# A change to a kernel

A Trainium2 kernel in Tile. Each change is traced through the code before it is run; then its result is given, and at the end why.

## The inputs

From the reference program:

~~~python
D_MODEL = 1024
BATCH = 1
SEQ = 2048
DEPTH = 1
EXPAND = 2
D_MIX = EXPAND * D_MODEL
D_CONV = D_MIX // 2
D_LRU = D_MIX - D_CONV
N_CONV_HEADS = 8
N_LRU_HEADS = 16
LRU_HEAD_DIM = D_LRU // N_LRU_HEADS
SHORT_CONV_WIDTH = 3
LRU_CONV_WIDTH = 4
RG_LRU_C = 8.0
RMS_EPS = 1e-6
IN_COLS = 4 * D_CONV + 2 * D_LRU
kernel_name = "hymba_shortconv_rglru_hybrid"
_drawn_inputs = setup_inputs
def setup_inputs(seed: int = 0) -> dict:
    key = jax.random.key(seed)
    ks = jax.random.split(key, 16)
    f32 = jnp.float32
    x = jax.random.normal(ks[0], (BATCH, SEQ, D_MODEL), f32)
    ln_g = 1.0 + 0.02 * jax.random.normal(ks[1], (D_MODEL,), f32)
    w_in = jax.random.normal(ks[2], (D_MODEL, IN_COLS), f32) * D_MODEL ** -0.5
    conv_w = jax.random.normal(ks[3], (SHORT_CONV_WIDTH, D_CONV), f32) * SHORT_CONV_WIDTH ** -0.5
    lru_conv_w = jax.random.normal(ks[4], (LRU_CONV_WIDTH, D_LRU), f32) * LRU_CONV_WIDTH ** -0.5
    lru_conv_b = 0.02 * jax.random.normal(ks[5], (D_LRU,), f32)
    w_a = jax.random.normal(ks[6], (N_LRU_HEADS, LRU_HEAD_DIM, LRU_HEAD_DIM), f32) * LRU_HEAD_DIM ** -0.5
    b_a = 0.02 * jax.random.normal(ks[7], (D_LRU,), f32)
    w_i = jax.random.normal(ks[8], (N_LRU_HEADS, LRU_HEAD_DIM, LRU_HEAD_DIM), f32) * LRU_HEAD_DIM ** -0.5
    b_i = 0.02 * jax.random.normal(ks[9], (D_LRU,), f32)
    a_init = jax.random.uniform(ks[10], (D_LRU,), f32, minval=0.9, maxval=0.999)
    lam = jnp.log(a_init) - jnp.log1p(-a_init)
    conv_out_g = 1.0 + 0.02 * jax.random.normal(ks[11], (D_CONV,), f32)
    lru_out_g = 1.0 + 0.02 * jax.random.normal(ks[12], (D_LRU,), f32)
    w_out = jax.random.normal(ks[13], (D_MIX, D_MODEL), f32) * D_MIX ** -0.5
    final_g = 1.0 + 0.02 * jax.random.normal(ks[14], (D_MODEL,), f32)
    return {"x": x, "ln_g": ln_g, "w_in": w_in, "conv_w": conv_w,
            "lru_conv_w": lru_conv_w, "lru_conv_b": lru_conv_b,
            "w_a": w_a, "b_a": b_a, "w_i": w_i, "b_i": b_i, "lam": lam,
            "conv_out_g": conv_out_g, "lru_out_g": lru_out_g,
            "w_out": w_out, "final_g": final_g}
def setup_inputs(seed=0):
    import zlib
    import numpy as np
    out = dict(_drawn_inputs(seed))
    spreads = {}
    factors = {'ln_g': 2.87,
     'b_a': 8.0,
     'b_i': 8.0,
     'conv_out_g': 32.34,
     'lru_out_g': 32.691,
     'final_g': 8.26,
     'lru_conv_b': 3.058}
    for name, (base, spread) in spreads.items():
        noise = np.random.default_rng([zlib.crc32(name.encode()), seed]).standard_normal(out[name].shape)
        drawn = base * np.exp(spread * noise) if base else spread * noise
        out[name] = __import__('jax').numpy.asarray(drawn.astype(out[name].dtype))
    for name, factor in factors.items():
        out[name] = (out[name] * factor).astype(out[name].dtype)
    return out
~~~

## The kernel

This version passes the check below. Parts that the changes do not touch are left out, as marked.

~~~python
from contextlib import ExitStack
import numpy as np
import concourse.bass as bass
import concourse.bacc as bacc
import concourse.tile as tile
from concourse import mybir
from concourse.bass_utils import run_bass_kernel_spmd
from concourse.masks import make_identity
from concourse._compat import with_exitstack
F32 = mybir.dt.float32
F32R = mybir.dt.float32r
AF = mybir.ActivationFunctionType
ALU = mybir.AluOpType
P = 128
D = 1024
S = 2048
C = 512
NC = S // C
NB = C // P
KT = D // P
# ... lines 21 to 28 left out
def hymba_kernel(ctx: ExitStack, tc: tile.TileContext, x, xt, w_in, par, lamc, w_gate, w_out, final_g, out):
    nc = tc.nc
    tp_ = ctx.enter_context(tc.tile_pool(name="tset", bufs=1))
    sp = ctx.enter_context(tc.tile_pool(name="sset", bufs=7))
    rawp = ctx.enter_context(tc.tile_pool(name="rawp", bufs=8))
    work = ctx.enter_context(tc.tile_pool(name="work", bufs=1))
# ... lines 35 to 37 left out
    pss = ctx.enter_context(tc.tile_pool(name="pss", bufs=2, space=bass.MemoryType.PSUM))
# ... lines 39 to 49 left out
        return work.tile([P, n], dt, tag=tag, bufs=bufs, name=name)
# ... lines 51 to 83 left out
    def make_klam():
        w = [small.tile([P, KT], F32, tag=f"kl{j}", name="kl") for j in range(4)]
        neg, s, s2, acc = w
        nc.vector.tensor_scalar(out=neg, in0=lam, scalar1=-1.0, scalar2=None, op0=ALU.mult)
# ... lines 88 to 90 left out
        return lambda: klam_rest(neg, s, s2, acc)
    def klam_rest(neg, s, s2, acc):
        nc.vector.tensor_scalar(out=acc, in0=s, scalar1=2.0, scalar2=None, op0=ALU.add)
        nc.vector.reciprocal(out=acc, in_=acc)
        nc.vector.tensor_tensor(out=s, in0=s, in1=acc, op=ALU.mult)
        nc.vector.tensor_tensor(out=s2, in0=s, in1=s, op=ALU.mult)
        nc.vector.tensor_scalar(out=acc, in0=s2, scalar1=1.0 / 15, scalar2=1.0 / 13,
                                op0=ALU.mult, op1=ALU.add)
        for k in (11, 9, 7, 5, 3):
            nc.vector.tensor_tensor(out=acc, in0=acc, in1=s2, op=ALU.mult)
            nc.vector.tensor_scalar(out=acc, in0=acc, scalar1=1.0 / k, scalar2=None, op0=ALU.add)
        nc.vector.tensor_tensor(out=acc, in0=acc, in1=s2, op=ALU.mult)
        nc.vector.tensor_tensor(out=acc, in0=acc, in1=s, op=ALU.mult)
        nc.vector.tensor_tensor(out=acc, in0=acc, in1=s, op=ALU.add)
        nc.vector.tensor_scalar(out=neg, in0=neg, scalar1=0.0, scalar2=None, op0=ALU.max)
        nc.vector.scalar_tensor_tensor(out=acc, in0=acc, scalar=2.0, in1=neg,
                                       op0=ALU.mult, op1=ALU.add)
        nc.vector.tensor_scalar(out=nklam, in0=acc, scalar1=4.0, scalar2=None, op0=ALU.mult)
        nc.vector.tensor_scalar(out=klam, in0=acc, scalar1=-8.0, scalar2=None, op0=ALU.mult)
    due = []
    work_on = [None]
    def at(slots, *fs):
        if slots == 0:
            for f in fs:
                f()
        else:
            due.append([slots, fs])
# ... lines 118 to 129 left out
    def low(v, hl, eng=None):
        tt(hl[1], v, hl[0].bitcast(F32), ALU.subtract, eng)
    held = [None]
    def defer(f):
        if held[0] is None:
            f()
        else:
            held[0].append(f)
    def release():
        fs, held[0] = held[0] or (), None
        for f in fs:
            f()
    def s_tile(dst, i):
        t = sp.tile([P, 2, C], F32R, tag="s", name="s")
        dst[i] = (t[:, 0, :], t[:, 1, :])
        return t
    def s_plan(n, r, dst):
        a11, a12, a21, a22 = r
        t, tiles = {}, {}
        def add(i):
            if i == 2:
                t[2] = aux("s1")
                tt(t[2], a21, a22, ALU.add)
            elif i == 1:
                t[1] = aux("s2")
                tt(t[1], t[2], a11, ALU.subtract)
            elif i == 3:
                tt(a21, a11, a21, ALU.subtract)
            else:
                tt(t[1], a12, t[1], ALU.subtract)
        def val(i):
            return {0: a11, 1: t.get(1), 2: t.get(2), 3: a21, 4: a12, 5: t.get(1), 6: a22}[i]
        def hi(i):
            tiles[i] = s_tile(dst, i)
            nc.scalar.copy(dst[i][0], val(i))
        def lo(i, eng=None):
# ... lines 166 to 172 stand in the diff
                lambda: (defer(lambda: hi(3)), lo(1)),
                lambda: (hi(2), lo(3), add(5)),
# ... lines 175 to 181 stand in the diff
    def s_loads(src, dst, order=ORDER, at_=ORDER):
        def one(i, q):
            tile_ = s_tile(dst, i)
            nc.sync.dma_start(tile_.bitcast(F32), src[q])
        return [lambda: None] + [lambda i=i, q=q: one(i, q) for i, q in zip(order, at_)]
    home = {i: i for i in range(7)}
    def t_tile(i, j):
        hi = tp_.tile([P, C], F32R, tag=f"th{home[i]}{j}", name="th")
        lo = tp_.tile([P, C], F32R, tag=f"tl{home[i]}{j}", name="tl")
        return hi, lo
    class TPrep:
        def __init__(self, j, r, dst):
            self.j, self.r, self.dst, self.t = j, r, dst, {}
        def val(self, i):
            b11, b12, b21, b22 = (self.r.get(n) for n in range(4))
            return {0: b11, 1: self.t.get(1), 2: self.t.get(2), 3: b12, 4: b21, 5: b22,
                    6: self.t.get(1)}[i]
        def hi(self, i, v=None):
            self.dst[i, self.j] = hl = t_tile(i, self.j)
            nc.scalar.copy(hl[0], self.val(i) if v is None else v)
        def lo(self, i, eng=None, v=None):
            low(self.val(i) if v is None else v, self.dst[i, self.j], eng)
    steps = [(kind, 0, k) for k in range(KT) for kind in "lab"]
    steps += [(kind, 1, k) for kind, k in zip("lablab", (0, 1, 1, 1, 0, 0))]
    steps += [(kind, 1, k) for k in range(2, KT) for kind in "lab"]
    steps += [("o", 0, m) for m in range(KT)]
    steps += [("o", 1, m) for m in (2, 3, 4, 5, 6, 7, 0, 1)]
    X_LATE = (0, 1)
    cols = {"l": (GLX, GLG), "a": (GC, GX), "b": (GB, GG)}
    def set_of(n):
        kind, h, _ = steps[n]
        return h + (2 if kind == "o" else 0)
    def opens(n):
        return n > 0 and set_of(n) != set_of(n - 1)
    def load_z(h, m, zr, wait):
        r = [piece("raw") for _ in range(4)]
        fs = []
        for i in range(2):
# ... lines 220 to 232 left out
            for q in range(2):
# ... lines 234 to 239 left out
                elif q == 1:
                    norms(z2, (1 - h) * KT, KT)
                zq = zq.rearrange("p (k t) -> p k t", k=NB)
                fs.append(lambda zz=zz, zq=zq: tt(zz, zz, zq, ALU.mult))
# ... lines 244 to 247 left out
    def load_s(n, d=2):
        kind, h, k = steps[n]
        if kind == "o":
            return load_z(h, k, True, d)[0]
        r = [piece("raw") for _ in range(4)]
        r[1], r[2] = r[2], r[1]
        for i in range(2):
            for q in range(2):
                nc.sync.dma_start(r[2 * i + q], w_in[cols[kind][i] + k, q])
        return r
# ... lines 258 to 274 left out
    def jobs():
        tjobs = [(t, j) for t in (2, 3) for j in range(NB)]
        for ph, m in ((0, 0), (0, 1), (1, 2), (1, 3)):
# ... lines 278 to 301 left out
            def more():
                if b:
# ... lines 304 to 307 left out
                    at(1, lambda: [nc.sync.dma_start(to[n], v) for n, v in enumerate((b22, b11, b12, b21))])
# ... lines 309 to 316 left out
            else:
                items = [(n, v, nothing) for n, v in enumerate((a12, a22, a11, a21))]
            for n, (i, v, after) in enumerate(items):
# ... lines 320 to 325 left out
                nc.scalar.copy(t[:, 0:C], v)
# ... lines 327 to 346 left out
    class Change:
# ... lines 348 to 356 left out
        def cut(self, todo):
            for i, j in todo:
                if (i, j) not in self.dst:
                    self.dst[i, j] = t_tile(i, j)
                nc.scalar.copy(self.dst[i, j][0], self.r[i, j])
            for i, j in todo:
                low(self.r[i, j], self.dst[i, j])
# ... lines 364 to 402 left out
        def of_w(self, q):
# ... lines 404 to 410 left out
            if q in (6, 7, 9, 15):
                self.place((3, 1, 2, 6)[(6, 7, 9, 15).index(q)])
# ... lines 413 to 415 left out
        def place(self, i):
            for j in range(NB):
                th, tl = self.dst[i, j] = t_tile(i, j)
                self.r[i, j] = tl.bitcast(F32)
                nc.sync.dma_start(self.r[i, j], td[self.t, j][(1, 2, 3, 6).index(i)])
# ... lines 421 to 426 left out
    def norm_rows(b):
# ... lines 428 to 430 left out
        nc.scalar.activation(out=junk, in_=x0[b], func=AF.Square, accum_out=ss)
        nc.scalar.activation(out=rs, in_=ss, func=AF.Sqrt, scale=1.0 / D, bias=eps)
        nc.vector.reciprocal(out=rs, in_=rs)
        nc.vector.tensor_scalar(out=x0[b], in0=x0[b], scalar1=rs, scalar2=0.0, op0=ALU.mult, op1=ALU.add)
# ... lines 435 to 438 left out
        for _ in range(n):
            nc.tensor.transpose(spun[0][:, 0:P], ident, ident)
    def turn(c, kt, dst, act):
        pool, tag = ((pss, "s"), (psu, "u"))[act]
        tp = pool.tile([P, C], F32, tag=tag, name="tp")
        for b in range(NB):
            nc.tensor.transpose(tp[:, b * P:(b + 1) * P], x0[c * NB + b][:, kt * P:(kt + 1) * P], ident)
        g = pt[:, LN_G + kt:LN_G + kt + 1]
        if act:
            nc.scalar.activation(out=dst, in_=tp, func=AF.Copy, scale=g)
        else:
            nc.vector.tensor_scalar(out=dst, in0=tp, scalar1=g, scalar2=None, op0=ALU.mult)
    def second_half():
        rs, rst = [small.tile([P, R], F32, tag=f"rs{n}", name="rs4") for n in range(2)]
        nc.vector.memset(rs, 1.0)
        def rows(c, b, ss):
            t = wt("hl", "xrow", bufs=HL)
            r0 = ((2 + c) * NB + b) * P
            nc.sync.dma_start(t, x[r0:r0 + P, :])
            at(3, lambda: nc.scalar.activation(out=t, in_=t, func=AF.Square, accum_out=ss[:, b:b + 1]))
        def root(c, ss):
            def store():
                for q in range(P // R):
                    nc.sync.dma_start(rsx[c][:, q * R:(q + 1) * R], rst[q * R:q * R + NB, :])
            nc.scalar.activation(out=rs[:, 0:NB], in_=ss, func=AF.Sqrt, scale=1.0 / D, bias=eps)
            at(1, lambda: nc.vector.reciprocal(out=rs[:, 0:NB], in_=rs[:, 0:NB]))
            at(1, lambda: nc.vector.transpose(rst, rs))
            at(3, store)
        def cols(c, kt):
            t2 = wt("hl", "xcol", bufs=HL)
            rb, t = t2[:, 0:C], t2[:, C:2 * C]
            nc.sync.dma_start(rb.rearrange("p (b q) -> p b q", b=NB),
                              rsx[c].rearrange("(o b) p -> o b p", o=1).broadcast_to((P, NB, P)))
            nc.sync.dma_start(t, xt[kt * P:(kt + 1) * P, (2 + c) * C:(3 + c) * C])
            at(3, lambda: nc.vector.scalar_tensor_tensor(
# ... lines 474 to 480 stand in the diff
                at(free.pop(0) - 7, lambda c=c, b=b: rows(c, b, ss[c]))
            at(free[0] - 6, lambda c=c: root(c, ss[c]))
        for c in range(2):
            for kt in range(KT):
                at(free.pop(1) - 7, lambda c=c, kt=kt: cols(c, kt))
    normed = [False, False]
    sums, summed = [None], [0]
    def head_norms(h):
        sm_ = sums[0]
        rt, = hl_tile("rt")
        rh, rl = rt[:, 0:C], rt[:, C:2 * C]
        d = 2 if h else 0
        at(6 + d, lambda: hl_done(1))
        v = {}
        def split():
            nc.scalar.copy(rh, sm_)
            tt(rl, sm_, rh.bitcast(F32), ALU.subtract)
        def add():
            v["ps"] = pss.tile([P, C], F32, tag="s", name="norm_ps")[:NR, 0:KT * R]
            parts = [(n, q) for n in range(2) for q in (rh, rl)]
            for m, (n, q) in enumerate(parts):
                nc.tensor.matmul(v["ps"], sel[n], q[:, (1 - n) * KT * R:(2 - n) * KT * R],
                                 start=m == 0, stop=m == 3)
        def root():
            v["rs"] = aux("hn")[:NR, 0:KT * R]
            nc.vector.transpose(v["rs"], v["ps"])
            nc.scalar.activation(out=v["rs"], in_=v["rs"], func=AF.Sqrt, scale=inv_hd, bias=eps[:NR])
        def store():
            for w in range(3):
                k0 = (w + 1) % 3 * KT
                for q in range(4):
                    p0 = w * R + q * 8
                    nc.sync.dma_start(
                        rsd[h].rearrange("i b k t -> (i b) k t")[:, k0:k0 + KT, q * R:(q + 1) * R],
                        v["rs"][p0:p0 + 8].rearrange("p (k r) -> p k r", k=KT))
# ... lines 516 to 531 left out
    def finish(d0, h, kt, y, sil, gain, to=None):
        z = sil if to is None else to
        def f1():
            nc.vector.scalar_tensor_tensor(out=z, in0=y, scalar=gain, in1=sil,
                                           op0=ALU.mult, op1=ALU.mult)
# ... lines 537 to 542 left out
        at(d0 + 2, lambda: nc.scalar.activation(out=y, in_=y, func=AF.Square))
        at(d0 + 3, lambda: head_sums(h, kt, y))
    def silu(g, late=0, eng=None):
# ... lines 546 to 550 left out
        at(4 + late, lambda: tt(g, g, sg[0], ALU.mult, eng or nc.gpsimd))
    def load_gate_w(k):
# ... lines 553 to 556 left out
        def part():
            nc.gpsimd.tensor_scalar(out=bh, in0=bd, scalar1=1.0, scalar2=0.0, op0=ALU.mult, op1=ALU.add)
            nc.gpsimd.tensor_tensor(out=bl, in0=bd, in1=bh.bitcast(F32), op=ALU.subtract)
        at(3, part)
# ... lines 561 to 563 left out
    def lru(h, k, late=0, early=0):
        o1 = wt("o1", "xl", n=N2 + 4)
# ... lines 566 to 568 left out
        else:
            nc.scalar.copy(o1[:, 0:4], hx[:, k, :])
# ... lines 571 to 576 left out
        def cj(j):
            nc.vector.scalar_tensor_tensor(out=v["u"], in0=o1[:, 1 + j:1 + j + N2], scalar=lw[j],
                                           in1=v["u"], op0=ALU.mult, op1=ALU.add)
        def keep():
            if h == 0:
                nc.scalar.copy(hx[:, k, :], o1[:, N2:N2 + 4])
        def sth():
            v["st"] = st = hl_tile("st", 2)
            at(6, lambda: hl_done(2))
            for j, hi in enumerate((LO, HI)):
                nc.scalar.copy(st[j][hi], v["u"][hi])
        def stl():
            st = v["st"]
            for i in range(2):
                sl = slice(i * C, (i + 1) * C)
                for j, (hi, lo) in enumerate(((LO, HI), (HI, LO))):
                    tt(st[j][lo, sl], v["u"][hi, sl], st[j][hi, sl].bitcast(F32), ALU.subtract)
        def gates(i):
# ... lines 595 to 598 left out
            for j in range(2):
                ps.append(pss.tile([P, C], F32, tag="s", name="gate"))
# ... lines 601 to 603 left out
        def sigs(i):
            sl = slice(i * C, (i + 1) * C)
            for j, (hi, lo) in enumerate(((LO, HI), (HI, LO))):
                for g_, src, bias in ((v["r"], hi, BA), (v["i"], lo, BI)):
                    nc.scalar.activation(out=g_[hi, sl], in_=v["ps"][j][src], func=AF.Sigmoid,
                                         bias=pt[src, bias + k:bias + k + 1])
        def s0():
            tt(v["u"], v["i"], v["u"], ALU.mult)
        def s1():
            v["T"] = wt("ig", "T", bufs=IG)
            nc.scalar.activation(out=v["T"], in_=v["r"], func=AF.Tanh, scale=nklam[:, k:k + 1])
        def s1b():
            nc.scalar.activation(out=v["r"], in_=v["r"], func=AF.Exp, scale=klam[:, k:k + 1])
        def s2():
            nc.scalar.activation(out=v["T"], in_=v["T"], func=AF.Sqrt)
        def s3():
            nc.vector.scalar_tensor_tensor(out=v["u"], in0=v["r"], scalar=1.0, in1=v["u"],
                                           op0=ALU.add, op1=ALU.mult)
        def s4():
            tt(v["u"], v["T"], v["u"], ALU.mult)
        def s5():
            r = v["r"]
            init = 0.0 if h == 0 else hl[:, k:k + 1]
            nc.vector.tensor_tensor_scan(out=r, data0=r, data1=v["u"], initial=init,
                                         op0=ALU.mult, op1=ALU.add)
# ... lines 629 to 634 left out
        def put(which, bank, other):
            dst = {11: o1[:, 4:4 + C], 12: o1[:, 4 + C:4 + N2], 21: g[:, 0:C], 22: g[:, C:N2]}[which]
            combine(dst, bank, other)
            if other is RAW:
                return
            if which == 12:
                at(1, c0)
                at(2, lambda: cj(1), lambda: cj(2), keep, gw)
                at(3, lambda: cj(3))
                for slots, *fs in ((5 - early, sth), (6 - early, stl), (8, lambda: gates(0)), (8, lambda: sigs(0)),
                                   (10, lambda: gates(1)), (11 - h - early, lambda: sigs(1)), (12, s1, s0),
                                   (13, s1b), (14, s2, s3), (15, s4), (16, s5), (17, out_)):
                    at(slots + late, *fs)
            if which == 21:
                silu(g, late, nc.vector if late or not h else None)
        return put
    RAW = "raw"
    def combine(dst, bank, other):
        if other is None or other is RAW:
            nc.scalar.copy(dst, bank)
        elif other is rsb.get(0):
            tt(dst, dst if bank is None else bank, other, ALU.mult)
# ... lines 657 to 660 left out
    def conv_a(h, k):
# ... lines 662 to 665 left out
        else:
            at(4, lambda: nc.scalar.copy(p[:, 2:4], hp[:, k, :]))
# ... lines 668 to 671 left out
        def mj(j):
            nc.vector.scalar_tensor_tensor(out=tcur["t"], in0=p[:, 2 + j:2 + j + N2], scalar=cw[j],
                                           in1=tcur["t"], op0=ALU.mult, op1=ALU.add)
        def keep():
            if h == 0:
                nc.scalar.copy(hp[:, k, :], p[:, 2 + N2:4 + N2])
        def put(which, bank, other):
            if which in (11, 12):
                combine(p[:, 4:4 + C] if which == 11 else p[:, 4 + C:4 + N2], bank, other)
            else:
                if which not in xx:
                    xx[which] = aux("xx")
                combine(xx[which], bank, other)
                if other is RAW:
                    return
            if which == 12:
                at(1, lambda: tt(p[:, 4 + C:4 + N2], p[:, 4 + C:4 + N2], xx[22], ALU.mult))
            if which == 21:
                tt(p[:, 4:4 + C], p[:, 4:4 + C], xx[21], ALU.mult)
                at(1, lambda: defer(m1))
                at(2, lambda: mj(1), lambda: mj(2), keep)
        return put
    def conv_b(h, k):
        g = wt("o2", "gb", bufs=O2)
        def put(which, bank, other):
            t = tcur["t"]
            if which == 11 and other is None:
                tt(t[:, 0:C], bank, t[:, 0:C], ALU.mult)
            elif which == 11:
                tt(other, bank, other, ALU.add)
                tt(t[:, 0:C], other, t[:, 0:C], ALU.mult)
            elif which == 12 and other is None:
                tt(t[:, C:N2], bank, t[:, C:N2], ALU.mult)
            elif which == 12:
                tt(other, bank, other, ALU.add)
                tt(t[:, C:N2], other, t[:, C:N2], ALU.mult)
            else:
                combine(g[:, 0:C] if which == 21 else g[:, C:N2], bank, other)
            if which == 21:
                silu(g, 0, None if h else nc.vector)
                finish(5 if h and k == KT - 1 else 6, h, k, t, g, pt[:, CG + k:CG + k + 1])
        return put
    fg = [None]
    sm_u2, sm_q1 = [None], [None]
    def outp(ph, m):
# ... lines 717 to 730 left out
        def rows(first, i):
            load(i)
            first.append(row(i))
        last = ph == 1 and m == 1
        if ph == 1 and m in X_LATE:
# ... lines 736 to 739 left out
            at(3 if last else 4, lambda: (add[0](), add.append(row(order[1]))))
            at(5 if last else 7, lambda: add[1]())
        elif ph == 1 or m not in X_LATE:
# ... lines 743 to 745 left out
        def fin(i):
# ... lines 747 to 756 left out
            def f1():
                nc.scalar.activation(out=xr[i], in_=ob[i], func=AF.Square, accum_out=rs)
                nc.scalar.activation(out=rs, in_=rs, func=AF.Sqrt, scale=1.0 / D, bias=eps)
            def f2():
                nc.vector.reciprocal(out=rs, in_=rs)
                nc.vector.scalar_tensor_tensor(out=ob[i], in0=ob[i], scalar=rs, in1=fg[0],
                                               op0=ALU.mult, op1=ALU.mult)
# ... lines 764 to 769 left out
        def put(which, bank, other):
            i, d = which // 10 - 1, which % 10 - 1
            combine(ob[i][:, d * C:(d + 1) * C], bank, other)
            if which == 12:
                fin(0)
            if which == 21:
                fin(1)
        half = [slice(d * C, (d + 1) * C) for d in range(2)]
        sq = [small.tile([P, 4], F32, tag="sq", bufs=2, name="sq") for _ in range(2)] if last else None
        def square(i, d, n):
            nc.scalar.activation(out=xr[i][:, half[d]], in_=ob[i][:, half[d]], func=AF.Square,
                                 accum_out=sq[i][:, n:n + 1])
        def bias(i):
            nc.vector.tensor_scalar(out=sq[i][:, 1:2], in0=sq[i][:, 0:1], scalar1=1.0 / D, scalar2=EPS,
                                    op0=ALU.mult, op1=ALU.add)
# ... lines 785 to 791 left out
        def scaled(i, d):
            nc.vector.scalar_tensor_tensor(out=ob[i][:, half[d]], in0=ob[i][:, half[d]], scalar=sq[i][:, 3:4],
                                           in1=fg[0][:, half[d]], op0=ALU.mult, op1=ALU.mult)
            store(i, d, nc.sync)
        def put_last(which, bank, other):
# ... lines 797 to 801 left out
                tt(xr[1][:, half[0]], xr[1][:, half[0]], sm_u2[0], ALU.add)
                tt(xr[0][:, half[0]], xr[0][:, half[0]], sm_q1[0], ALU.add)
            elif which == 11:
                square(0, 0, 0)
                bias(1)
                tt(ob[1][:, half[1]], ob[1][:, half[1]], fg[0][:, half[1]], ALU.mult)
            elif which == 12:
                square(0, 1, 2)
                bias(0)
                root(0)
                scaled(0, 0)
            else:
                square(1, 0, 2)
                scaled(0, 1)
                root(1)
                scaled(1, 0)
                nc.scalar.activation(out=ob[1][:, half[1]], in_=ob[1][:, half[1]], func=AF.Copy,
                                     scale=sq[1][:, 3:4])
                store(1, 1, nc.scalar)
        return put_last if last else put
    def mm(bank, S_, T_, i, j, start, stop, more=False, k=None):
        sh, sl = S_[i]
        th, tl = T_[i if k is None else k, j]
        js = slice(j * P, (j + 1) * P)
        for n, (a, b) in enumerate(((sh, th), (sh, tl), (sl, th))):
            nc.tensor.matmul(bank, a[:, js], b, start=start and n == 0, stop=stop and n == 2,
                             skip_group_check=more)
    def bank(s=False):
        if s:
            return pss.tile([P, C], F32, tag="s", name="bank")
        return psu.tile([P, C], F32, tag="u", name="bank")
    def sm(tag):
        return small.tile([P, C], F32, tag=tag, name=tag)
    N = len(steps)
    T = {}
# ... lines 837 to 842 stand in the diff
            kind, h, k = steps[n]
# ... lines 844 to 850 stand in the diff
                order = dict(order=BLOCKS, at_=range(4) if kind == "o" else BLOCKS)
            elif opens(n - 1):
                order = dict(order=AFTER, at_=AFTER)
            plan[n] = s_loads(src, Sn[n], **order) if src is not None else s_plan(n, load_s(n, d), Sn[n])
    def prep(n, s):
        if n < N:
            plan[n][s]()
    ENG = mybir.EngineType
    g = nc.gpsimd
    with tc.manual_schedule(engines={ENG.PE, ENG.Activation, ENG.DVE, ENG.Pool, ENG.SP}):
        spin(34)
        klam_late = make_klam()
        Wr = [[piece("raw") for _ in range(4)] for _ in range(2)]
        tr = [{} for _ in range(NB)]
        raw0 = [wt("hl", "traw", bufs=HL) for _ in range(NB)]
        for j in range(NB):
            for i in range(2):
                tr[j][2 * i] = raw0[j][:, i * C:(i + 1) * C]
        def get_w(m, i):
            half, q = divmod(i, 2)
            nc.sync.dma_start(Wr[m][i], w_in[cols[steps[m][0]][half] + steps[m][2], q])
        def get_x(kt):
            nc.sync.dma_start(tr[kt % NB][kt // NB * 2], xt[kt * P:(kt + 1) * P, 0:C])
        for f, *v in ((get_w, 0, 0), (get_x, 0), (get_w, 0, 2), (get_x, 1), (get_x, 2), (get_x, 3),
                      (get_w, 0, 1), (get_x, 4), (get_w, 0, 3), (get_x, 5), (get_x, 6), (get_x, 7),
                      (get_w, 1, 0), (get_w, 1, 2), (get_w, 1, 1), (get_w, 1, 3)):
            f(*v)
        for b in range(NB, 2 * NB):
            nc.sync.dma_start(x0[b], x[b * P:(b + 1) * P, :])
        xh = [[tp_.tile([P, C], F32, tag=f"{t}2{b}", name="xh") for t in ("th", "tl")] for b in range(NB)]
        for b in range(NB):
            for n in range(2):
                nc.sync.dma_start(xh[b][n], x[b * P:(b + 1) * P, n * C:(n + 1) * C])
        Sp = [{} for _ in range(PLAIN)]
        Tp = [TPrep(j, tr[j], T) for j in range(NB)]
        S0 = {}
        def s_hi(m, i, eng=None):
            if m == 1 and i == 3:
                Sp[m][i] = t_tile(1, 3)
            else:
                t = s_tile(Sp[m], i)
                if m == 0:
                    S0[i] = t
            if eng is None:
                nc.scalar.copy(Sp[m][i][0], Wr[m][i])
            else:
                eng.tensor_scalar(out=Sp[m][i][0], in0=Wr[m][i], scalar1=1.0, scalar2=None, op0=ALU.mult)
        def s_lo(m, i, eng=None):
            low(Wr[m][i], Sp[m][i], eng)
        def gain(kt):
            return pt[:, LN_G + kt:LN_G + kt + 1]
        def raw_hi(kt, eng=None):
            i, j = kt // NB * 4, kt % NB
            T[i, j] = t_tile(i, j)
            if eng is None:
                nc.scalar.activation(out=T[i, j][0], in_=tr[j][i // 2], func=AF.Copy, scale=gain(kt))
            else:
                eng.tensor_scalar(out=T[i, j][0], in0=tr[j][i // 2], scalar1=gain(kt), scalar2=None, op0=ALU.mult)
        def raw_lo(kt):
            i, j = kt // NB * 4, kt % NB
            nc.vector.scalar_tensor_tensor(out=T[i, j][1], in0=tr[j][i // 2], scalar=gain(kt),
                                           in1=T[i, j][0].bitcast(F32), op0=ALU.mult, op1=ALU.subtract)
        s_hi(0, 0, nc.vector)
        raw_hi(0, nc.vector)
        s_lo(0, 0)
        s_hi(0, 2)
        raw_lo(0)
        s_lo(0, 2)
        for kt in range(1, NB):
            raw_hi(kt)
            raw_lo(kt)
        s_hi(0, 1)
        s_lo(0, 1)
# ... lines 924 to 936 stand in the diff
            t = T[ts[part], j]
            order = ((a, 0, 0), (b, 0, 0), (a, 1, 0), (b, 1, 0), (a, 0, 1), (b, 0, 1)) if spread else (
                (a, 0, 0), (a, 0, 1), (a, 1, 0), (b, 0, 0), (b, 0, 1), (b, 1, 0))
            for n, ((bk, s), w, v) in enumerate(order):
                first = part == 0 and j == 0 and (n < 2 if spread else n % 3 == 0)
                last = part == 1 and j == NB - 1 and n % 3 == 2
                nc.tensor.matmul(bk, s[w][:, j * P:(j + 1) * P], t[v], start=first, stop=last,
                                 skip_group_check=True)
        raw = [[bank(), bank()] for _ in range(2)]
        for part in range(2):
            for j in range(NB):
                products(0, raw[0], part, j, (0, 4), j == 0)
        for b in range(NB, 2 * NB):
            norm_rows(b)
        lru0 = lru(0, 0)
        lru0(11, raw[0][0], RAW)
        lru0(21, raw[0][1], RAW)
        def second(j):
            for n, tag in ((1, "tl6"), (3, "th6")):
                tr[j][n] = tp_.tile([P, C], F32, tag=f"{tag}{j}", name="traw")
            for i in range(2):
                turn(1, j + i * NB, tr[j][2 * i + 1], i)
            B12 = T[3, j] = t_tile(3, j)
# ... lines 960 to 980 stand in the diff
        conv0 = conv_a(0, 0)
        conv0(21, raw[1][1], RAW)
        def roots():
            ps = pss.tile([P, C], F32, tag="s", name="rsb")
            for b in range(NB):
                nc.tensor.transpose(ps[:, b * P:(b + 1) * P], rs0[:, b:b + 1].broadcast_to((P, P)), ident)
            rsb[0] = sm("rr")
            nc.scalar.copy(rsb[0], ps)
        def scaled(j):
            for i in (0, 4):
                v = tr[j][i // 2]
# ... lines 992 to 1012 stand in the diff
        lru0(22, c22, None)
        lru0(12, c12, None)
        second_half()
        bits = []
        def bit(j):
            b11, b12, b21, b22 = (tr[j][n] for n in range(4))
            def copy(i, v):
                T[i, j] = t_tile(i, j)
                nc.scalar.copy(T[i, j][0], v)
            return [lambda: tt(b11, b12, b11, ALU.subtract),
                    lambda: (copy(2, b11), tt(b12, b22, b12, ALU.subtract)),
                    lambda: (tt(b22, b22, b11, ALU.subtract), low(b11, T[2, j])),
                    lambda: (copy(1, b22), last(j), low(b22, T[1, j]))]
        t6 = {}
        def last(j):
            t6[j] = aux("t6") if j == 3 else sm(("q1", "u2", "rr")[j])
            tt(t6[j], tr[j][2], tr[j][3], ALU.subtract)
        for j in range(NB):
            bits += bit(j)
        def do_bits(n):
            for f in bits[:n]:
                f()
            del bits[:n]
        def plain(m, order, after):
            cc = {}
            for s, which in enumerate(order):
                cc[which] = bank()
                aa, (ku, kl) = (0, 2)[which // 10 - 1], ((0, 4), (3, 5))[which % 10 - 1]
                for part in range(2):
                    tick()
                    after(2 * s + part)
                    for j in range(NB):
                        mm(cc[which], Sp[m], T, aa + part, j, part == 0 and j == 0,
                           part == 1 and j == NB - 1, k=(ku, kl)[part])
                yield which, cc[which]
        def after1(s):
            s_hi(2, (2, 3, 0, 1)[s])
            do_bits(2)
            s_lo(2, (2, 3, 0, 1)[s])
            if s == 2:
                conv0(11, raw[1][0], rsb[0])
                conv0(22, kept[22], None)
        kept = {}
        for which, b in plain(1, (22, 12), after1):
# ... lines 1057 to 1078 stand in the diff
            S_ = Sn[n]
            last = n + 1 == N
            new = not last and set_of(n + 1) != set_of(n)
            soon = n + 2 < N and set_of(n + 2) != set_of(n + 1)
            put = lru(h, k, 2) if opens(n) and kind == "l" else consumer[kind](h, k)
            if n == 3 * KT + 6:
                work_on[0] = jobs()
            if opens(n):
                cc = {}
                for s, (which, i, t) in enumerate(((12, 1, 5), (22, 3, 5), (11, 1, 4), (21, 3, 4),
                                                   (11, 0, 0), (12, 0, 7), (22, 2, 7), (21, 2, 0))):
                    tick()
                    change.slot(8 + s)
                    if s in (0, 3, 4, 6):
                        prep(n + 1, (3, 4, 5, 6)[(0, 3, 4, 6).index(s)])
                    first = which not in cc
                    if first:
                        cc[which] = bank()
                    for j in range(NB):
                        mm(cc[which], S_, T, i, j, first and j == 0, not first and j == NB - 1, k=t)
                    if not first:
                        put(which, cc[which], None)
                    if s == 4:
                        load_next(n + 2, 4)
                continue
            late = opens(n - 1)
            bk = {}
            slots = (0, 6) + ORDER[1:] if not late else AFTER
            if kind != "o" and n > 1 and opens(n - 2):
                slots = (0, 3, 1, 6, 2, 4, 5)
            for s in range(6 if late else 8 if new or last else 7):
                i = slots[s]
                place[0] = {"l": 0, "a": 7, "b": 14}.get(kind, 0) + s
                if i == 2 and slots[3] == 6:
                    held[0] = []
                tick()
# ... lines 1115 to 1121 left out
                if late:
                    if i != 1 or kind != "o":
                        change.slot(16 + s)
                    if s == 0:
                        prep(n, 7)
                elif n > 0 and opens(n - 2):
                    if s == 0:
                        prep(n, 5)
                        prep(n, 6)
                    elif s == 2:
                        prep(n, 7)
                elif s == 0:
                    held[0] = []
                    prep(n, 6)
                elif s == 2:
                    prep(n, 7)
                if new and s > 0:
                    if s in (1, 3, 4, 5):
                        prep(n + 1, (1, 3, 4, 5).index(s) + 1)
                    elif s > 5:
                        prep(n + 2, s - 5)
                elif s > 0:
                    if i == 2 and not late and held[0] is None or i == 1 and late:
                        held[0] = []
                    if i != 2 or kind != "o" or not late:
                        prep(n + 1, s - 1)
                if s == 3:
                    load_next(n + 2, 3 if late else 4)
                if i == 6 and not late and s < 4:
                    if pend is not None:
# ... lines 1152 to 1155 left out
                        for j in range(NB):
                            mm(B, S6, T, 6, j, alone and j == 0, j == NB - 1, not alone)
# ... lines 1158 to 1164 left out
                for j in range(NB):
                    mm(bk[b], S_, T, i, j, first and j == 0, j == NB - 1, not first)
                if i == 0:
                    q1 = sm_q1[0] = sm("q1")
                    nc.scalar.copy(q1, bk["A"])
                    release()
                elif i == 1:
                    u2 = sm_u2[0] = sm(("u2", "rr")[n % 2])
                    nc.scalar.copy(u2, bk["A"])
                    release()
                    if late and kind == "o":
                        change.slot(16 + s)
                elif i == 2:
                    rr = sm(("rr", "u2")[n % 2])
                    nc.scalar.copy(rr, bk["A"])
                    release()
                    put(22, bk["B"], rr)
                    if late:
                        put(12, bk["D"], rr)
                        if kind == "o":
                            prep(n + 1, s - 1)
                elif i == 4:
                    put(11, bk["C"], q1)
                elif i == 5 and not late:
                    put(12, bk["A"], None)
                elif i == 6:
                    put(21, bk["B"], u2)
            if new:
                T = T2
            elif not last:
                pend = (S_, bk["B"], put, u2)
# ... lines 1196 to 1201 left out
def kernel(**inputs):
# ... lines 1203 to 1212 left out
    host = {
        "x": a["x"].reshape(S, D),
        "xt": a["x"].reshape(S, D).T,
# ... lines 1216 to 1225 left out
    for name, v in host.items():
        v = np.ascontiguousarray(v)
        arrays[f"in_{name}_dram"] = v
        args.append(nc.dram_tensor(f"in_{name}_dram", v.shape, mybir.dt.from_np(v.dtype),
                                   kind="ExternalInput").ap())
    args.append(nc.dram_tensor("out_0_dram", (S, D), F32, kind="ExternalOutput").ap())
# ... lines 1232 to 1235 left out
~~~

## The check

Each version is built for the chip and then run in the instruction-level simulator with its race detector on. The run must end, and the outputs must be finite and agree with the reference within bounds. A version can fail by a data race, a semaphore race, a deadlock, NaN or inf, wrong values, a read of memory that it has not written, or a refusal by the build. The simulator fills memory that was never written with NaN and refuses most reads of bytes that still belong to an earlier tile. Tile gives a tile its slot at its first write; tiles of one tag take their slots in the order in which the code first writes them, while other ready work may be reordered; a deadlock over slots is found when the kernel is built.

## Change 1, to the kernel above

~~~diff
--- before.py
+++ after.py
@@ -166,7 +166,7 @@
             low(val(i), dst[i], eng)
             if PLAIN <= n < 3 * KT:
                 at(3 if eng else 2, lambda: nc.sync.dma_start(sd[n][i], tiles[i].bitcast(F32)))
-        g = nc.gpsimd if PLAIN < n < 3 * KT else None
+        g = nc.gpsimd if PLAIN + 6 < n < 3 * KT else None
         return [lambda: (add(2), add(1)),
                 lambda: (hi(0), lo(0, g), add(3)),
                 lambda: defer(lambda: hi(1)),
@@ -175,7 +175,7 @@
                 lambda: (hi(4), lo(4, g), lo(2)),
                 lambda: defer(lambda: hi(5)),
                 lambda: (hi(6), lo(6, g), lo(5))]
-    PLAIN = 3
+    PLAIN = 4
     ORDER = (0, 1, 3, 2, 4, 5, 6)
     AFTER = (0, 4, 5, 1, 3, 2, 6)
     BLOCKS = (1, 3, 0, 2)
@@ -474,7 +474,7 @@
                 out=t, in0=t, scalar=pt[:, LN_G + kt:LN_G + kt + 1], in1=rb,
                 op0=ALU.mult, op1=ALU.mult))
             at(5, lambda: nc.sync.dma_start(xnd[c][kt], t))
-        free = [21 * k + s - 2 for k in range(KT) for s in (2, 15, 17, 20) if 21 * k + s > 20]
+        free = [21 * k + s - 1 for k in range(KT) for s in (2, 15, 17, 20) if 21 * k + s > 20]
         ss = [small.tile([P, NB], F32, tag="ss4", bufs=2, name="ss4") for _ in range(2)]
         for c in range(2):
             for b in range(NB):
@@ -837,6 +837,8 @@
     Sn = {}
     plan = {}
     consumer = {"l": lru, "a": conv_a, "b": conv_b, "o": outp}
+    redone = [n for n, (kind, h, k) in enumerate(steps) if h == 1 and kind != "o" and
+              0 < 3 * k + "lab".index(kind) < PLAIN]
     def load_next(n, d=2):
         if n < N:
             Sn[n] = {}
@@ -844,7 +846,7 @@
             src = None
             if kind == "o":
                 src = so[h, k] if (h, k) in made else None
-            elif h == 1 and (k > 0 or kind == "l"):
+            elif h == 1 and n not in redone:
                 src = sd[3 * k + "lab".index(kind)]
             order = {}
             if opens(n):
@@ -924,13 +926,13 @@
         raw_hi(4)
         raw_lo(4)
         s_hi(0, 3)
-        s_lo(0, 3, g)
+        s_lo(0, 3)
         for kt in range(NB + 1, 2 * NB):
             raw_hi(kt)
             raw_lo(kt)
         for i in (0, 2, 1, 3):
             s_hi(1, i)
-            s_lo(1, i, g if i > 1 else None)
+            s_lo(1, i)
         klam_late()
         def products(m, cc, part, j, ts, spread=False):
             a, b = ((cc[n], Sp[m][2 * n + part]) for n in range(2))
@@ -960,21 +962,17 @@
             nc.scalar.copy(B12[0], tr[j][1])
             Tp[j].hi(5)
             low(tr[j][1], B12)
-            Tp[j].lo(5, g)
+            Tp[j].lo(5)
         for part in range(2):
             for j in range(NB):
-                if part == 1 and j == 2:
-                    second(0)
+                if part == 1 and j > 1:
+                    second(j - 2)
                 products(1, raw[1], part, j, (0, 4))
         rs0, rest = [small.tile([P, NB], F32, tag="ss4", bufs=2, name="ss0") for _ in range(2)]
         for b in range(NB):
             for n in range(2):
                 v, acc = xh[b][n], (rs0, rest)[n][:, b:b + 1]
-                if n:
-                    nc.vector.scalar_tensor_tensor(out=v, in0=v, scalar=1.0, in1=v, op0=ALU.mult, op1=ALU.mult,
-                                                   accum_out=acc)
-                else:
-                    nc.scalar.activation(out=v, in_=v, func=AF.Square, accum_out=acc)
+                nc.scalar.activation(out=v, in_=v, func=AF.Square, accum_out=acc)
         tt(rs0, rs0, rest, ALU.add)
         nc.scalar.activation(out=rs0, in_=rs0, func=AF.Sqrt, scale=1.0 / D, bias=eps)
         nc.vector.reciprocal(out=rs0, in_=rs0)
@@ -992,21 +990,29 @@
                 nc.vector.scalar_tensor_tensor(out=v, in0=v, scalar=gain(j + i), in1=rsb[0],
                                                op0=ALU.mult, op1=ALU.mult)
                 Tp[j].hi(i)
-                Tp[j].lo(i, g)
+        def scaled_lo(j):
+            for i in (0, 4):
+                Tp[j].lo(i)
         Wr.append(load_s(2))
         for i in range(4):
             nc.sync.dma_start(sd[0][i], S0[i].bitcast(F32))
         c12, c22 = bank(), bank()
         for j in range(NB):
-            if j + 1 < NB:
-                second(j + 1)
+            if j + 2 < NB:
+                second(j + 2)
             if j == 2:
                 roots()
                 lru0(11, None, rsb[0])
                 lru0(21, None, rsb[0])
-            if j >= 2:
-                scaled(2 * j - 4)
-                scaled(2 * j - 3)
+                scaled(0)
+                scaled(1)
+            if j == 3:
+                scaled_lo(0)
+                scaled(2)
+                scaled_lo(1)
+                scaled(3)
+                scaled_lo(2)
+                scaled_lo(3)
             for cc, n in ((c12, 0), (c22, 2)):
                 mm(cc, Sp[0], T, n, j, j == 0, False, k=3)
                 mm(cc, Sp[0], T, n + 1, j, False, j == NB - 1, k=5)
@@ -1057,22 +1063,40 @@
             kept[which] = b
         conv0(12, kept[12], None)
         conv0(21, None, rsb[0])
-        load_next(3)
+        Wr.append(load_s(3))
         def after2(s):
-            do_bits(2)
-            if s in (1, 2, 3, 4, 6, 7):
-                prep(3, (0, 1, 2, 3, 0, 4, 5)[s - 1])
-            if s >= 4:
-                j = s - 4
-                for i, v in ((3, tr[j][1]), (6, t6[j])):
-                    T[i, j] = t_tile(i, j)
-                    nc.scalar.copy(T[i, j][0], v)
-                for i, v in ((3, tr[j][1]), (6, t6[j])):
-                    low(v, T[i, j])
+            if s % 2 == 0:
+                s_hi(3, (2, 3, 0, 1)[s // 2])
+            do_bits(1)
+            if s % 2 == 0:
+                s_lo(3, (2, 3, 0, 1)[s // 2])
+            if s > 5:
+                for j in (2 * s - 12, 2 * s - 11):
+                    T[6, j] = t_tile(6, j)
+                    nc.scalar.copy(T[6, j][0], t6[j])
         put = conv_b(0, 0)
         for which, b in plain(2, (22, 12, 11, 21), after2):
             put(which, b, None)
         load_next(4)
+        def after3(s):
+            if s in (1, 2, 3, 4, 6, 7):
+                prep(4, (0, 1, 2, 3, 0, 4, 5)[s - 1])
+            if s >= 6:
+                js = (2 * s - 12, 2 * s - 11)
+                for j in js:
+                    T[3, j] = t_tile(3, j)
+                    nc.scalar.copy(T[3, j][0], tr[j][1])
+                for j in js:
+                    low(tr[j][1], T[3, j])
+                at(s - 5, lambda: [low(t6[j], T[6, j]) for j in js])
+        put = lru(0, 1)
+        for which, b in plain(3, (11, 12, 22, 21), after3):
+            if which == 12:
+                kept[0] = b
+            else:
+                put(which, b, None)
+        put(12, kept[0], None)
+        load_next(5)
         pend = None
         for n in range(PLAIN, N):
             kind, h, k = steps[n]
~~~

### Trace

1. The hunks in order.
 - `s_plan`: `g` is Pool only for n > 10; n = 4..10 do `lo` on VectorE.
 - `PLAIN = 4`: step 3 (l, h 0, k 1) becomes a plain product, and `Sp` has four dicts.
 - `free`: each entry is one larger.
 - `redone` decides which second-half steps recompute S instead of reading `sd`.
 - `s_lo(0,3)`, `s_lo(1,i)`, `Tp[j].lo(5)` move from Pool to VectorE.
 - `second` is called two ahead; the second Square accumulation moves to ScalarE.
 - `scaled` loses its `lo`, which becomes `scaled_lo`.
 - `Wr.append(load_s(3))` replaces `load_next(3)`. `after2` now makes `Sp[3]`, one bit per slot, and the hi half of T[6].
 - `after3`, `lru(0, 1)` and `load_next(5)` are new.

2. Does any step read `sd` bytes nobody stores? `redone` keeps h = 1 steps with 0 < 3k + index < 4: a0, b0 and l1. By `zip("lablab", (0, 1, 1, 1, 0, 0))` the second half opens l0, a1, b1, l1, a0, b0 at n = 24..29, so the redone steps are n = 27, 28, 29. Index 0 is stored from `S0`; indices 4 to 23 are stored under `PLAIN <= n < 3 * KT`. Index 3 is neither stored nor read. The redone `s_plan` has n >= 24, so it stores nothing.

3. Is n = 27 prepared in a legal order? In n = 26 the slots are (0, 3, 1, 6, 2, 4, 5), and `prep(27, s - 1)` runs at s = 1..6. At s = 3, `defer(lambda: hi(1))` finds `held[0]` None after the release at i = 1, so it runs at once. At s = 4, i = 2, `held[0] = []` is set; `hi(3)` is deferred while `lo(1)` finds `dst[1]`. The release after that matmul emits `hi(3)`, before `lo(3)` at s = 5. Items 6 and 7 come at s = 0 and 2 of n = 27.
 Tag "s" has 7 slots. At s = 2 the live tiles are n = 25's 6, n = 26's 1, 2, 4, 5, 6, and the new 0: seven. Each later tile follows matmuls that freed one.

4. Raw pieces around it: `load_s(27)` is issued at n = 25, s = 3, `load_s(28)` at n = 26 and `load_s(29)` at n = 27, s = 3. Tag "raw" has 8 pieces; those of 27 are last read by `lo(6)` at n = 27, s = 2, before 29 loads. Whether `Change` holds raw pieces during n = 25 is in omitted lines; `place` is printed and reads into the `tl` tiles instead.

5. Slots of "s" at the start. m = 0 takes 4, m = 1 takes 3 (its i = 3 is in `t_tile(1, 3)`), and m = 2 takes m = 0's slots after their products and stores. In `after2`, m = 3 writes at s = 0, 2, 4, 6 in order 2, 3, 0, 1. The first three take m = 1's slots. The fourth at s = 6 needs one from m = 2: order (22, 12, 11, 21) last reads S0 at s = 4 and S1 at s = 5, both already emitted. No cycle.
 In `plain(3)`, three slots are free from m = 2. Step 4 writes tile 0 at s = 2, 1 at s = 3, 3 at s = 4, then 2 at s = 6 and 4 at s = 7. Order (11, 12, 22, 21) ends S0 at s = 2 and S1 at s = 3, so both late tiles have slots. Tiles 5 and 6 come in n = 4, after S2 and S3 end.

6. Prep of step 4 in `after3`: s = 1, 2, 3, 4, 6, 7 call items 0, 1, 2, 3, 4, 5. The loop at n = 4 gives 6 and 7. `pend` is None there, and the printed guard `if pend is not None` covers that case.

7. Raw weights: `load_s(3)` reuses m = 1's pieces, last read by `s_lo(1, i)`; `load_s(4)` reuses those of m = 2, read in `after1`; `load_s(5)` reuses m = 3's, last read at s = 6 of `after2`. All reads are emitted earlier.

8. Is T[3] overwritten while still B12? `plain` uses T[3] and T[5] for 12 and 22. In `plain(3)` those are s = 2..5, and T[3, j] is rewritten at s = 6 (j = 0, 1) and 7 (j = 2, 3). The modified `tr[j][1]` comes from `tt(b12, b22, b12, ALU.subtract)`, finished in `after2`. T[3] is next used at n = 4, s = 3.

9. T[6] shares tags with the raw data: `tr[j][3]` is in th6j and `tr[j][1]` in tl6j. The hi half is written at `after2` s = 6 and 7. `after1` ran 8 bits (j = 0, 1); `do_bits(1)` runs bit 8 + s, so j = 2 ends at s = 3 and j = 3 at s = 7, and the copy follows `do_bits(1)`. The last reader of th63, `low(b22, T[1, 3])`, is thus emitted before the copy.
 The lo half must follow `low(tr[j][1], T[3, j])`. It does: `at(s - 5, ...)` fires one tick after s = 6 and two after s = 7, the latter at n = 4, s = 1. `js` is local to each call, so the lambda keeps its pair.

10. Do the `t6` values survive until then? t6[0] "q1" and t6[1] "u2" are read at the s = 7 tick, before n = 4 writes q1. t6[2] "rr" is read at n = 4, s = 1. With n even, `("u2", "rr")[n % 2]` gives "u2" at s = 2, and "rr" is written at s = 4. An odd start would have used "rr" for u2. `rsb[0]`, also "rr", is last read by `conv0(21, None, rsb[0])`, before bit 11 writes t6[2]. T[6] is first multiplied in n = 5.

11. Timing of "hl". `raw0` holds tr[j][0] and tr[j][2], now read until tick 12 (4 + 8). The first `rows` fires at 22 - 7 = tick 15, after that. `plain(3)` has 8 ticks where step 3 had 7, so n = 4 begins at tick 21 instead of 20; the +1 in `free` restores alignment for n >= 4. `put(12)` is at tick 20 instead of 19, so gates and st of `lru(0, 1)` keep their places too.

12. `lru` puts: 11 after s = 1, 22 after s = 5, 21 after s = 7, then 12. `put(22)` writes "o2" at tick 18, after lru0's `out_` at 17. Its `c0` comes a tick after 12, with all of o1 written. The 12 bank is held beside at most two others; the size of `psu` is not printed.

13. Start of the kernel: `second(0)` and `second(1)` come in part 1 at j = 2 and 3, `second(2)` and `second(3)` at j = 0 and 1 of the next loop, each before its `mm` at j. Its inputs from `norm_rows` are emitted earlier. `scaled_lo(j)` follows `scaled(j)` for every j and precedes the bits that alter tr. T[0] and T[4] are next read in `plain(2)`. ScalarE Square with `accum_out` on SBUF matches the Trainium skill's account of ACTIVATE (ScalarE: Activation LUTs).

14. Weighing: no printed line breaks an order or leaves a read unwritten. The remaining doubts are omitted lines: `place[0]` is not set during `plain(3)`, and `Change` may use raw pieces. The riskiest new access is the T[6] lo write into tl6j, closed by `at(s - 5, ...)` coming after `low(tr[j][1], T[3, j])`. The forecast is a pass.

Verdict before the run: it passes the check (chance of passing: 75 in 100).

### Result

The version passed the check.

## Why change 1 passed

A near version deadlocked:

~~~text
DeadlockException: Deadlock detected!
Tile p_1208 (needed by I-1270, InstMemset from kernel.py::665) is waiting for a slot of tag 'o1' of pool 'work' (bufs=1); all of that tag's slots are held by xl_1033.
Tile tl_976 (needed by I-978, InstTensorTensor from kernel.py::129) is waiting for a slot of tag 'tl60' of pool 'tset' (bufs=1); all of that tag's slots are held by traw_475.
If the tiles on a line above must be live at the same time, raise bufs= for their tag or give some of them another tag.
  line 1256, in kernel: with tile.TileContext(nc) as tc:
~~~

From that version to this one:

~~~diff
--- before.py
+++ after.py
@@ -475,5 +475,5 @@
                 op0=ALU.mult, op1=ALU.mult))
             at(5, lambda: nc.sync.dma_start(xnd[c][kt], t))
-        free = [21 * k + s + 2 for k in range(KT) for s in (2, 15, 17, 20) if 21 * k + s > 20]
+        free = [21 * k + s - 1 for k in range(KT) for s in (2, 15, 17, 20) if 21 * k + s > 20]
         ss = [small.tile([P, NB], F32, tag="ss4", bufs=2, name="ss4") for _ in range(2)]
         for c in range(2):
@@ -1075,5 +1075,4 @@
                     T[6, j] = t_tile(6, j)
                     nc.scalar.copy(T[6, j][0], t6[j])
-                    low(t6[j], T[6, j])
         put = conv_b(0, 0)
         for which, b in plain(2, (22, 12, 11, 21), after2):
@@ -1090,4 +1089,5 @@
                 for j in js:
                     low(tr[j][1], T[3, j])
+                at(s - 5, lambda: [low(t6[j], T[6, j]) for j in js])
         put = lru(0, 1)
         for which, b in plain(3, (11, 12, 22, 21), after3):
~~~

The easiest place to break is the lo half of `T[6, j]`. `second` puts the raw piece `tr[j][1]` in tag tl6j by `((1, "tl6"), (3, "th6"))`, and the pool "tset" has `bufs=1`. That piece is still needed in `after3` by `nc.scalar.copy(T[3, j][0], tr[j][1])` and `low(tr[j][1], T[3, j])`.

In this version `at(s - 5, lambda: [low(t6[j], T[6, j]) for j in js])` queues the first write of the tl6j tile behind both reads, so the slot is released before VectorE needs it.

The near version wrote `low(t6[j], T[6, j])` in `after2`. Its other difference, `+ 2` in `free`, moves loads of tag "hl", which the message does not name. The message names this pair: tl_976, needed by an InstTensorTensor, waits for tag tl60, held by traw_475; by the printed tags and names these are `T[6, 0]` lo and `tr[0][1]`. VectorE is under `tc.manual_schedule`, so it cannot pass the waiting subtract to reach the later `low(tr[j][1], T[3, j])` that would free the slot. The p_1208 wait on tag o1, held by xl_1033, is likely a consequence: `lru(0, 1)` cannot finish on the same blocked engine.

The deciding rule comes from the code, the printed check and the message: a one-slot tag's next first write must not precede, on the same in-order engine, the last reader of the tile holding it.

The trace in hindsight. The forecast was right. Step 9 decided it: it saw that `tr[j][1]` sits in tl6j and that the lo write "must follow `low(tr[j][1], T[3, j])`", which is exactly the order the near version lacks. Its ticks recount correctly: the s = 6 pair fires at s = 7, the s = 7 pair at n = 4, s = 1. Step 1 is only loose, since of the `s_lo(1, i)` calls just those with i > 1 were on Pool before.

Step 12 on the size of `psu`, step 4 on raw pieces in `Change`, and the `place[0]` doubt in step 14 rest on left-out lines. The pass settles these for the build and simulator only; a chip was not run.

To carry over. When a piece of raw data is parked in a one-slot tag and the reads of it move to a later step, check that the first write of that tag's next tile moves behind the last of those reads on the same manually ordered engine.
